# A change to a kernel

A Trainium2 kernel in Tile. Each change is traced through the code before it is run; then its result is given, and at the end why.

## The inputs

From the reference program:

~~~python
D_MODEL = 1024
BATCH = 1
SEQ = 512
DEPTH = 2
GRID_W = 64
CTX_LEN = 256
HEAD_DIM = 64
BLOCK = 128
WINDOW = 128
A_HEADS = 4
A_KV_HEADS = 2
B_HEADS = 4
B_KV_HEADS = 2
C_HEADS = 8
C_Q_RANK = 256
C_KV_RANK = 128
C_NOPE_DIM = 64
C_ROPE_DIM = 32
C_V_DIM = 64
D_MIX = (A_HEADS + B_HEADS) * HEAD_DIM + C_HEADS * C_V_DIM
D_FF = 4 * D_MODEL
ROPE_THETA = 10000.0
NORM_EPS = 1e-6
NEG_INF = -1e30
DEEPNORM_ALPHA = (2 * DEPTH) ** 0.25
DEEPNORM_BETA = (8 * DEPTH) ** -0.25
IN_SPLITS = (A_HEADS * HEAD_DIM, A_KV_HEADS * HEAD_DIM, A_KV_HEADS * HEAD_DIM,
             B_HEADS * HEAD_DIM, B_KV_HEADS * HEAD_DIM, B_KV_HEADS * HEAD_DIM,
             C_Q_RANK, C_KV_RANK, C_ROPE_DIM)
IN_OFFSETS = tuple(int(o) for o in np.cumsum(IN_SPLITS)[:-1])
D_IN = int(sum(IN_SPLITS))
F32 = jnp.float32
N_EVEN = (DEPTH + 1) // 2
N_ODD = DEPTH // 2
N_MOD = 6
ATT_WIDTH = D_MODEL // 2
HY_WIDTH = D_MODEL - ATT_WIDTH
ATT_V_DIM = 128
ATT_HEADS = ATT_WIDTH // ATT_V_DIM
def setup_inputs(seed=0):
    out = dict(first_inputs(seed))
    for name, value in second_inputs(seed + 1).items():
        if name != "x":
            out[name + "_2"] = value
    return out
def setup_inputs(seed=0):
    import zlib
    import numpy as np
    out = dict(_drawn_inputs(seed))
    spreads = {}
    factors = {'ctx': 7.382,
     'c_ctx': 2.763,
     'b_mod': 6.613,
     'sink_a': 64.0,
     'q_norm_b': 8.0,
     'k_norm_b': 8.0,
     'mla_q_norm': 8.0,
     'mla_kv_norm': 8.0,
     'w_uq': 5.301,
     'w_uk': 5.691,
     'norm1_g_2': 2.803,
     'mix_b_in_2': 4.504,
     'mix_b_out_2': 46.427,
     'lam_q1_2': 4.934,
     'lam_q2_2': 8.0,
     'lam_k2_2': 8.0,
     'subln_g_2': 21.622,
     'hy_conv_b_2': 8.0,
     'hy_pos_b1_2': 6.779,
     'hy_freq1_2': 8.0,
     'hy_pos_b2_2': 5.454,
     'hy_freq2_2': 8.0,
     'pool_scale_2': 28.977,
     'norm2_g_2': 6.854}
    for name, (base, spread) in spreads.items():
        noise = np.random.default_rng([zlib.crc32(name.encode()), seed]).standard_normal(out[name].shape)
        drawn = base * np.exp(spread * noise) if base else spread * noise
        out[name] = jnp.asarray(drawn.astype(out[name].dtype))
    for name, factor in factors.items():
        out[name] = (out[name] * factor).astype(out[name].dtype)
    return out
~~~

## The kernel

This version passes the check below. Parts that the changes do not touch are left out, as marked.

~~~python
import math
from collections import deque
from contextlib import ExitStack
import numpy as np
import concourse.bass as bass
import concourse.tile as tile
from concourse import mybir
from concourse._compat import with_exitstack
F32 = mybir.dt.float32
F32R = mybir.dt.float32r
BF16 = mybir.dt.bfloat16
AF = mybir.ActivationFunctionType
ALU = mybir.AluOpType
AX = mybir.AxisListType
SEQ, CTX, D, FF = 512, 256, 1024, 4096
T = SEQ + CTX
# ... lines 17 to 51 left out
class Stream:
# ... lines 53 to 83 left out
    def get(self, ahead=True):
        i = self.n_get
        self.n_get += 1
        self.convert(i + 1)
        self.load(i + 1 + self.ahead)
        if ahead:
            self.convert(i + 2)
        return self.conv.pop(i)
class SideStream:
# ... lines 93 to 102 left out
    def get(self):
        while len(self.raw) < 3 and self.n < len(self.pieces):
            self.load()
        return self.raw.popleft()
class Packer:
    def __init__(self, k, width, dtype=F32R, name="pk"):
        self.k, self.width, self.dtype, self.name = k, width, dtype, name
        self.per = 1536 // width
        self.left, self.slots = [], []
    def take(self):
        if not self.left:
            t = self.k.B([self.per, self.width], self.dtype, self.name)
            self.slots.append(t)
            self.left = [t[:, i, :] for i in range(self.per)]
        return self.left.pop(0)
    def pair(self):
        return self.take(), self.take()
class LayerNorm:
    def __init__(self, k, z, c0, c1):
        self.k, self.z, self.c0, self.c1, self.n = k, z, c0, c1, c1 - c0
# ... lines 123 to 138 left out
        nc.scalar.copy(out=mean, in_=pm[:, 0:n])
# ... lines 140 to 159 left out
    def __init__(self, k, z, c0, c1, first=FIRST):
        self.k, self.z, self.c0, self.c1, self.n, self.first = k, z, c0, c1, c1 - c0, first
        self.s = k.norm_space(self.n)
        self.ps = None
# ... lines 164 to 192 left out
    def __init__(self, k, passes, spans, slots, v, y, blk, pair, c0=0, masks=(), sink=None, zero=None, nq=1):
        self.k, self.passes, self.spans, self.slots, self.v, self.y = k, passes, spans, slots, v, y
        self.blk, self.pair, self.c0, self.masks, self.sink, self.zero, self.nq = blk, pair, c0, masks, sink, zero, nq
# ... lines 196 to 207 left out
        ps = self.passes(self.blk)
# ... lines 209 to 293 left out
        nc.scalar.copy(out=tmp[r0:r0 + 64, :], in_=acc[64:128, 0:256])
# ... lines 295 to 331 left out
class Kernel:
    def __init__(self, ctx, tc, a, out):
        self.tc, self.nc, self.a, self.out = tc, tc.nc, a, out
        P = lambda name, **kw: ctx.enter_context(tc.tile_pool(name=name, **kw))
        self.const = P("const", bufs=1)
        self.ws = P("ws", bufs=2)
        self.wm = P("wm", bufs=2)
        self.wc = P("wc", bufs=2)
# ... lines 340 to 342 left out
        self.sm = P("sm", bufs=12)
# ... lines 344 to 354 left out
        self.ps2, self.ps1 = (self.banks.enter_context(self.tc.tile_pool(name=n, bufs=b, space=bass.MemoryType.PSUM))
                              for n, b in (("ps2", pairs), ("ps1", singles)))
    def B(self, shape, dtype=F32R, name="b"):
        n = int(np.prod(shape))
        assert n <= 1536
        v = self.b.tile([128, 1536], dtype, name=name, tag="b")[:, 0:n]
        if len(shape) == 2:
            v = v.rearrange("p (a b) -> p a b", a=shape[0])
        elif len(shape) == 3:
            v = v.rearrange("p (a b c) -> p a b c", a=shape[0], b=shape[1])
        return v
    def Tm(self, name="t", dtype=F32, n=T):
        return self.t.tile([128, n], dtype, name=name, tag="t")
    def P2(self, name="p2"):
        return self.ps2.tile([128, 1024], F32, name=name, tag="p2")
    def P1(self, name="p1"):
        return self.ps1.tile([128, 512], F32, name=name, tag="p1")
    def S2(self, name="s2"):
        return self.yt.tile([128, 16], F32, name=name, tag="yt")
    def S1(self, name="s1", n=1):
        return self.sm.tile([128, 8], F32, name=name, tag="sm")[:, 0:n]
# ... lines 376 to 400 left out
        for _ in gen:
# ... lines 402 to 424 left out
        for _ in range(n):
# ... lines 426 to 459 left out
        ps = self.P2("bc")
# ... lines 461 to 466 left out
        nc.scalar.copy(out=self.sbc[:, slot, :], in_=ps)
# ... lines 468 to 472 left out
        for row, slot in vecs:
# ... lines 474 to 480 left out
        tiles = list(tiles)
# ... lines 482 to 498 left out
        for row, slot in vecs:
# ... lines 500 to 510 left out
    def fold(self, slot, row, gsh, gsc, gname, bname):
        nc = self.nc
        sc = self.mods[:, row, gsc * 8:gsc * 8 + 8]
# ... lines 514 to 521 left out
    def rstd(self, ps, v, out, y, scale=1.0, e=0):
# ... lines 523 to 536 left out
    def split(self, hi, lo, src, scale=None):
        nc = self.nc
        if scale is None:
            nc.scalar.copy(out=hi, in_=src)
            nc.vector.tensor_tensor(out=lo, in0=src, in1=hi.bitcast(F32), op=ALU.subtract)
        else:
            nc.scalar.activation(out=hi, in_=src, func=AF.Copy, scale=scale)
            nc.vector.scalar_tensor_tensor(out=lo, in0=src, scalar=scale, in1=hi.bitcast(F32), op0=ALU.mult, op1=ALU.subtract)
    def dma(self, out, in_):
        self.nc.sync.dma_start(out=out.bitcast(F32), in_=in_.bitcast(F32))
    def proj(self, W, h, ranges, mid=None):
        wh, wl = W.get()
        ps = self.P2("pj")
# ... lines 550 to 555 left out
    def raw_proj(self, W, h, ranges, dst, mid=None):
        ps = self.proj(W, h, ranges, mid)
# ... lines 558 to 560 left out
    def early_proj(self, W, h, dsts, between=None):
# ... lines 562 to 569 left out
        for _, ps, rs, dst in jobs:
# ... lines 571 to 589 left out
        for _ in range(HN[self.layer][0]):
# ... lines 591 to 595 left out
        for _ in range(HN[self.layer][1]):
# ... lines 597 to 600 left out
        py = self.P1("rot")
        nc.tensor.matmul(py, lhsT=self.ones[perm], rhs=x, start=True, stop=True)
# ... lines 603 to 646 left out
        nc.scalar.copy(out=u[q, 512:T], in_=p[0:32, 512:T])
        self.split(kr[q, 0, :], kr[q, 1, :], u[q, :])
        yield
    def projections(self, W, h, qr, l, between=None):
        self.layer = l
        N = qr[-1][1]
        B = self.B
# ... lines 654 to 692 left out
        ws = [tuple(t[:, (k % 4) * 256:(k % 4) * 256 + 256] for t in (w0, w1)[k // 4]) for k in range(8)]
# ... lines 694 to 703 left out
    def v_tokens(self, hs, ws, nk, outs):
        nc = self.nc
        for g in range(3):
            ps = self.P1("vp")
            for i in range(2):
                tk = slice((2 * g + i) * 128, (2 * g + i) * 128 + 128)
                o = ps[:, i * 256:(i + 1) * 256]
                for k in range(nk):
                    wh, wl = ws[k]
# ... lines 713 to 723 left out
    def c_pair(self, wq, wkv, cq, ckv, kr, j, qs, ks, ranges):
        nc = self.nc
        N = ranges[-1][1]
# ... lines 727 to 788 left out
    def fc1_piece(self, W, h, groups, pk, sides=(), n=1):
        ws = [W.get(ahead=n == 1 or i == 0) for i in range(n)]
        acts = [pk.pair() for _ in range(n)]
        pss = [self.P2("f1") for _ in range(n)]
        for i, (c0, c1) in enumerate(groups):
# ... lines 794 to 797 left out
            for k in range(8):
                for (wh, wl), ps in zip(ws, pss):
                    s = slice(k * 128, k * 128 + 128)
                    rs = [(c0, c1)] if c1 <= 512 or c0 >= 512 else [(c0, 512), (512, c1)]
                    self.mm3(ps, wh[:, s], wl[:, s], *h[k], rs, k == 0, k == 7)
                    for side in sides[i + 1:]:
                        self.adv(side)
        c0, c1 = groups[0][0], groups[-1][1]
        for act, ps in zip(acts, pss):
# ... lines 807 to 809 left out
    def fc2_piece(self, W, acts, z, gs, m0):
        nc = self.nc
        wh, wl = W.get()
        rngs = [r for r, _ in gs]
        for mi in range(2):
            ps = self.P2("f2")
            for k in range(4):
                s = slice((k * 2 + mi) * 128, (k * 2 + mi) * 128 + 128)
                self.mm3(ps, wh[:, s], wl[:, s], *acts[k], rngs, k == 0, k == 3)
# ... lines 819 to 821 left out
    def last_pass(self, W, acts, nk, mper, z, gs, groups, norm, finish, key, late=0, each=None, before=None):
        nc, held, steps = self.nc, HELD[key], ADV[key]
        lns = [norm(rng) for rng in groups]
        full = [r for r, _ in gs]
        def mms(ps, piece, mi, rngs, ks):
            wh, wl = piece
            for k in ks:
                s = slice((k * mper + mi) * 128, (k * mper + mi) * 128 + 128)
                self.mm3(ps, wh[:, s], wl[:, s], *acts[k], rngs, k == 0, k == nk - 1)
# ... lines 831 to 840 left out
        while p < np - held:
            first = late and p == 0
            ws = [W.get(ahead=not first)]
            if first:
                ws.append(W.get(ahead=False))
            jobs = [(w, (p + i) * mper + mi, mi, self.P2("op")) for i, w in enumerate(ws) for mi in range(mper)]
# ... lines 847 to 850 left out
            for w, m, mi, ps in jobs:
                add(ps, m, full)
                if each is not None:
                    each()
            p += len(ws)
        if before is not None:
            before()
        W.convert(W.n_get + 4)
        ws = [W.get(ahead=False) for _ in range(held)]
        sides = []
        for rng in groups:
            for i, w in enumerate(ws):
# ... lines 863 to 871 left out
    def mlp(self, W, h, z, gs, groups, sides, norm, finish, g2):
        full = [(groups[0][0], groups[-1][1])]
        prev = None
        for c in range(8):
            pk = Packer(self, 512 if full[0][1] <= 512 else T, name="act")
# ... lines 877 to 887 left out
            if prev is not None:
# ... lines 889 to 894 left out
    def modulated(self, h, m, c0, c1, src, G, Bc, dve=False):
        nc = self.nc
        x = self.Tm("h32")[:, 0:c1 - c0]
        (nc.vector if dve else nc.gpsimd).tensor_scalar(out=x, in0=src, scalar1=G, scalar2=Bc, op0=ALU.mult, op1=ALU.add)
        self.split(h[m][0][:, c0:c1], h[m][1][:, c0:c1], x)
    def normed(self, h, m, rng, z, r, slot):
        nc = self.nc
        x = self.Tm("h32")[:, 0:rng[1] - rng[0]]
        hi, lo = (t[:, rng[0]:rng[1]] for t in h[m])
        B = self.dcol(slot + 1, m)
        nc.vector.scalar_tensor_tensor(out=x, in0=z, scalar=self.dcol(slot, m), in1=r, op0=ALU.mult, op1=ALU.mult)
        nc.scalar.activation(out=hi, in_=x, func=AF.Identity, bias=B)
        nc.vector.scalar_tensor_tensor(out=lo, in0=x, scalar=B, in1=hi.bitcast(F32), op0=ALU.add, op1=ALU.subtract)
    def residual(self, m, z, r, slot, after=None):
        nc = self.nc
        def f():
            nc.gpsimd.tensor_tensor(out=z, in0=z, in1=r, op=ALU.mult)
            nc.gpsimd.tensor_scalar(out=z, in0=z, scalar1=self.dcol(slot, m), scalar2=self.dcol(slot + 1, m), op0=ALU.mult, op1=ALU.add)
            if after is not None:
# ... lines 914 to 918 left out
    def mod_products(self, ps, piece, i):
        for kk in range(2):
            k = 2 * i + kk
            q = slice(32 * (k % 4), 32 * (k % 4) + 32)
            self.nc.tensor.matmul(ps[q, :], lhsT=self.svp[:, k, :], rhs=piece[:, kk, :], start=k < 4, stop=k >= 4)
    def mod_fold(self, ps, g):
        nc = self.nc
        row = self.Tm("row")[:, 0:512]
        nc.scalar.copy(out=row, in_=ps)
        for j in range(4):
            nc.tensor.matmul(ps[:, 2 * j:2 * j + 2], lhsT=row[:, j * 128:j * 128 + 128], rhs=self.sel, start=True, stop=True)
# ... lines 930 to 956 left out
    def start1(self):
        nc, a = self.nc, self.a
        raw = {}
        xs = [self.B([2, T], F32, "x") for _ in range(4)]
        W = self.W
# ... lines 962 to 966 left out
        def load_g(g):
            raw[g] = [self.B([2, 512], F32, "wn") for _ in range(4)]
            for i, t in enumerate(raw[g]):
# ... lines 970 to 981 left out
        pk = Packer(self, T, name="h")
        h = [pk.pair() for _ in range(8)]
# ... lines 984 to 993 left out
        def scale(b):
# ... lines 995 to 997 left out
        held = [self.p.tile([128, 1024], F32, name="held", tag="p")[:, 0:1] for _ in range(2)]
        last = self.wc.tile([128, 1024], F32, name="held", tag="wh")[:, 0:1]
# ... lines 1000 to 1004 left out
        scale(0)
        for t in (*first, *held):
            nc.vector.tensor_tensor(out=self.S1("held"), in0=t[:, 0:1], in1=h[3][1][:, 0:1].bitcast(F32), op=ALU.add)
# ... lines 1008 to 1012 left out
        scale(4)
        nc.vector.tensor_tensor(out=self.S1("held"), in0=last, in1=h[7][1][:, 0:1].bitcast(F32), op=ALU.add)
    def layer1(self, l, h, W, between=None):
# ... lines 1016 to 1024 left out
        def ycols(kt, r0, c0, n=256):
            if y[kt // 2] is None:
                y[kt // 2] = self.B([2, T], F32, "y")
# ... lines 1028 to 1064 left out
        def prepare(p):
            if p % 2 == 0:
                self.wq, self.wkv = W.get(ahead=False), W.get(ahead=False)
                vs[p], vs[p + 1] = self.B([6, 2, 128], F32R, "vc"), self.B([6, 2, 128], F32R, "vc")
                wv = tuple(t[:, 256:512] for t in self.wkv)
                yield from self.v_tokens([(ckv[:, 0, :], ckv[:, 1, :])], [wv], 1, (vs[p], vs[p + 1]))
            for i in range(2):
                qs[2 * p + i] = self.B([2, T], F32R, "qc")
                ks[2 * p + i] = self.B([2, T], F32R, "kc")
# ... lines 1074 to 1093 left out
        def fill(i):
            next(rest, None)
            if l == 0 and i >= MODS and i % 10 in (0, 2) and "l0.m2" not in self.done:
# ... lines 1097 to 1113 left out
        N = qr[-1][1]
        pk = Packer(self, N, name="ya")
        for kt in range(8):
            acts.append(pk.pair())
            self.split(*acts[kt], y[kt // 2][:, kt % 2, 0:N])
# ... lines 1119 to 1125 left out
        def each():
            for _ in range(OSTEP):
                if "l0.m2" not in self.done:
                    self.step(self.bg)
        groups = [(0, 256), (256, 512)] + ([] if last else [(512, 768)])
        hn, hpk = [None] * 8, Packer(self, N, name="hn")
        def finish(rng, ln):
            ctxg = rng[0] >= 512
            s = 2 if ctxg else 0
            def f(m, t, r):
                if hn[m] is None:
                    hn[m] = hpk.pair()
# ... lines 1138 to 1147 left out
    def load_R(self, src, n, scale=None, bias=None):
        nc = self.nc
        pk = Packer(self, n, F32, "R")
        R = [pk.take() for _ in range(8)]
        for m, r in enumerate(R):
            nc.sync.dma_start(out=r, in_=src[:, m, 0:n])
            if scale is not None:
                nc.gpsimd.tensor_scalar(out=r, in0=r, scalar1=scale, scalar2=1.0, op0=ALU.mult, op1=ALU.mult)
            if bias is not None:
# ... lines 1157 to 1159 left out
    def block1(self):
        nc, a = self.nc, self.a
        W = self.W = Stream(self, *a["stream"], 1)
# ... lines 1163 to 1169 left out
        self.tags |= {"l0.g1", "l0.m2"}
        bg.append(self.mod_groups(range(4, 10), {5: "l0.g1", 9: "l0.m2"}))
# ... lines 1172 to 1175 left out
        bg.append(J(a["wmod0"], range(40, 48), both0, "l0.g2", "bmod0"))
        bg.append(J(a["wmod1"], range(0, 16), [(2, 0), (3, 1)], "l1.m1", "bmod1"))
        bg.append(J(a["wmod1"], range(16, 24), [(2, 0)], "l1.g1", "bmod1"))
        bg.append(J(a["wmod1"], range(24, 40), [(2, 0)], "l1.m2", "bmod1"))
        bg.append(J(a["wmod1"], range(40, 48), [(2, 0)], "l1.g2", "bmod1"))
# ... lines 1181 to 1186 left out
        for l in range(2):
# ... lines 1188 to 1190 left out
            h2, hpk = [None] * 8, Packer(self, T, name="h")
            state = {}
            def finish(rng, ln, l=l, last=last, h2=h2, hpk=hpk, z=z):
                if last:
                    return self.to_block2(rng, ln, z, h2, hpk)
                if rng[0] == 0:
                    self.need("l1.m1")
# ... lines 1198 to 1202 left out
                def f(m, t, r):
                    if h2[m] is None:
                        h2[m] = hpk.pair()
# ... lines 1206 to 1209 left out
            if last:
                hpk = Packer(self, 512, name="a")
# ... lines 1212 to 1215 left out
            for i, _ in enumerate(self.side):
# ... lines 1217 to 1239 left out
    def context_job(self):
        nc, a = self.nc, self.a
        t0, t1 = self.B([6, 256], F32, "c2"), self.B([2, 256], F32, "c2")
# ... lines 1243 to 1254 left out
        W = SideStream(self, [a["mixk"][hd][:, h * 512:h * 512 + 512] for hd in range(4) for h in range(2)])
        for hd in range(4):
            ps = self.P1("ck")
            for h in range(2):
                w = W.get()
# ... lines 1260 to 1262 left out
            X = self.Tm("ckx")
            nc.scalar.activation(out=X[:, 0:256], in_=ps[:, 0:256], func=AF.Identity, bias=self.col("mixbk", hd), scale=1.0)
            kt = self.B([2, 256], F32R, "ckk")
# ... lines 1266 to 1269 left out
        for _ in range(VPRE):
# ... lines 1271 to 1274 left out
    def context_values(self, x):
        nc, a = self.nc, self.a
        W = SideStream(self, [a["mixv"][i][:, h * 512:h * 512 + 512] for i in range(4) for h in range(2)])
        vb = self.B([512], F32, "vb")
        nc.sync.dma_start(out=vb, in_=a["vbias"])
        for _ in range(VPRE):
            W.load()
            yield
        for g in range(2):
            ps = self.P2("cv")
            for i in range(4):
                w = W.get()
# ... lines 1287 to 1292 left out
            xs = self.Tm("cvx")
            for t in range(2):
                nc.vector.tensor_tensor(out=xs[:, t * 256:t * 256 + 256], in0=ps[:, 512 * t:512 * t + 256], in1=vb[:, g * 256:g * 256 + 256], op=ALU.add)
            v = self.B([2, 2, 256], F32R, "cvv")
            xv = xs[:, 0:512].rearrange("p (t h d) -> p h t d", t=2, h=2)
            for h in range(2):
                hi, lo = (v[:, h, q, :].rearrange("p (t d) -> p t d", t=2) for q in range(2))
                self.split(hi, lo, xv[:, h])
            self.dma(a["vctx"][:, 2 * g:2 * g + 2, :, :], v)
# ... lines 1302 to 1304 left out
    def stack_key(self, x, d):
        nc = self.nc
        for c in range(2):
            own, oth = slice(64 * c, 64 * c + 64), slice(64 - 64 * c, 128 - 64 * c)
            nc.scalar.copy(out=d[c][own], in_=x[own])
            nc.vector.tensor_tensor(out=d[c][oth], in0=x[own], in1=d[c][own].bitcast(F32), op=ALU.subtract)
    def stack_query(self, x, d, e):
        nc = self.nc
        for c in range(2):
            own, oth = slice(64 * c, 64 * c + 64), slice(64 - 64 * c, 128 - 64 * c)
            hi = d[c][own].bitcast(F32)
            nc.scalar.activation(out=d[c][own], in_=x[own], func=AF.Copy, scale=SC64)
            nc.scalar.activation(out=e[c][oth], in_=x[own], func=AF.Copy, scale=SC64)
            nc.vector.scalar_tensor_tensor(out=d[c][oth], in0=x[own], scalar=SC64, in1=hi, op0=ALU.mult, op1=ALU.subtract)
            nc.vector.scalar_tensor_tensor(out=e[c][own], in0=x[own], scalar=SC64, in1=hi, op0=ALU.mult, op1=ALU.subtract)
    def sine(self, ps, b, f, out):
        nc = self.nc
        q = slice(0, 64)
        x, n = self.Tm("sx")[q, 0:512], self.Tm("sn")[q, 0:512]
# ... lines 1324 to 1335 left out
    def filter_job(self):
        nc, a = self.nc, self.a
        z, fw = self.Tm("fz"), self.Tm("fw")
        nc.sync.dma_start(out=z[0:33, 0:512], in_=a["fz"])
        nc.sync.dma_start(out=fw[0:64, 0:128], in_=a["fw12"])
        ps = self.P1("fh")
        nc.tensor.matmul(ps[0:64, :], lhsT=fw[0:33, 0:64], rhs=z[0:33, 0:512], start=True, stop=True)
        hdn = self.B([2, 512], F32, "fhd")
        self.sine(ps, "fb1", "ff1", hdn[0:64, 0, :])
        for _ in range(LAG):
            yield
        ps = self.P1("fh")
        nc.tensor.matmul(ps[0:64, :], lhsT=fw[0:64, 64:128], rhs=hdn[0:64, 0, :], start=True, stop=True)
        self.sine(ps, "fb2", "ff2", hdn[0:64, 1, :])
        w3, dl = self.B([1024], F32, "fw3"), self.B([512], F32, "fdl")
        nc.sync.dma_start(out=w3[0:64, :], in_=a["fw3"])
        nc.sync.dma_start(out=dl, in_=a["fdelta"])
        for _ in range(LAG):
            yield
        F = SideStream(self, [a["dftf"][par][:, m * 512:m * 512 + 512] for par in range(2) for m in (1, 0)])
        tt = nc.vector.tensor_tensor
        for par in range(2):
            pk = Packer(self, 512, F32, "fpq")
            P, Q = [], []
            for k in range(2):
                ps = self.P2("ft")
                lt = hdn[0:64, 1, par + 256 * k:256 * k + 256:2]
                for d in range(2):
                    nc.tensor.matmul(ps[:, d * 512:d * 512 + 512], lhsT=lt, rhs=w3[0:64, d * 512:d * 512 + 512], start=True, stop=True)
                e, ha, hb = (self.Tm("fe")[:, 0:512] for _ in range(3))
                P.append(pk.take())
                Q.append(pk.take())
                nc.scalar.activation(out=e, in_=dl, func=AF.Exp, scale=self.col("fnegt", 2 * par + k))
                tt(out=ha, in0=ps[:, 0:512], in1=e, op=ALU.mult)
                tt(out=hb, in0=ps[:, 512:1024], in1=e, op=ALU.mult)
                if par == 0 and k == 0:
                    nc.vector.memset(hb[0:1, :], 0.0)
                nc.gpsimd.tensor_tensor(out=P[k], in0=ha, in1=hb, op=ALU.add)
                nc.gpsimd.tensor_tensor(out=Q[k], in0=ha, in1=hb, op=ALU.subtract)
                yield
            def spec(w, X, ft):
                ps = self.P1("fs")
                for k in range(2):
# ... lines 1379 to 1417 stand in the diff
    def to_block2(self, rng, ln, z, h, pk):
        nc, c0, c1 = self.nc, rng[0], rng[1]
        if c0 == 0:
            self.need("b0.m1")
            self.fold(12, 4, 0, 1, "n1g0", None)
        rms = RmsNorm(self, z, c0, c1, 0)
        def f(m, t, r):
            nc.vector.tensor_tensor(out=t, in0=t, in1=r, op=ALU.mult)
            if m % 2:
                nc.gpsimd.tensor_scalar(out=t, in0=t, scalar1=self.col("ln2g1", m), scalar2=self.col("ln2b1", m), op0=ALU.mult, op1=ALU.add)
            else:
                nc.scalar.activation(out=t, in_=t, func=AF.Identity, scale=self.col("ln2g1", m), bias=self.col("ln2b1", m))
# ... lines 1430 to 1434 left out
    def rms_apply(self, h, pk, rng, slot):
        nc, c0, c1 = self.nc, rng[0], rng[1]
        def f(m, t, r):
            if h[m] is None:
                h[m] = pk.pair()
            self.normed(h, m, rng, t, r, slot)
        return f
    def conv3(self, ps, j, out):
        nc = self.nc
        p = self.Tm("cp")
        nc.gpsimd.memset(p[:, 0:514:513], 0.0)
        nc.scalar.activation(out=p[:, 1:513], in_=ps[:, 0:512], func=AF.Identity, bias=self.col("mixbh", j), scale=1.0)
# ... lines 1447 to 1449 left out
    def early_pass(self, W, acts, z, gs):
        nc = self.nc
        rngs = [(c, min(c + 256, b)) for (a, b), _ in gs for c in range(a, b, 256)]
        for p in range(4):
            wh, wl = W.get()
            for mi in range(2):
                m = 2 * p + mi
                for c0, c1 in rngs:
                    ps = self.P1("eo")
                    for k in range(4):
                        s = slice((k * 2 + mi) * 128, (k * 2 + mi) * 128 + 128)
                        self.mm3(ps[:, 0:c1 - c0], wh[:, s], wl[:, s], *(t[:, c0:c1] for t in acts[k]), [(0, c1 - c0)], k == 0, k == 3)
# ... lines 1462 to 1465 left out
    def mixer(self, W, h, gs):
        nc, a = self.nc, self.a
        nc.scalar.dma_start(out=self.tab[:, 0:2, :], in_=a["tab2"].rearrange("p (a b) -> p a b", a=2))
        upk = Packer(self, 512, F32, "u")
        u = [upk.take() for _ in range(4)]
        for c in range(4):
            self.conv3(self.proj(W, h, XR), 8 + c, u[c])
            o = self.Tm("co")[:, 0:512]
# ... lines 1474 to 1476 left out
        pk = Packer(self, 512, name="U")
        for par in range(2):
            for k in range(2):
                ps = self.P1("ut")
                for c in range(4):
                    nc.tensor.transpose(ps[:, c * 128:c * 128 + 128], u[c][:, par + 256 * k:256 * k + 256:2], self.ident)
                U[par, k] = pk.pair()
                self.split(*U[par, k], ps)
        for c in range(4):
# ... lines 1486 to 1507 stand in the diff
            X = self.Tm("kx")
            nc.scalar.activation(out=X[:, 0:512], in_=ps[:, 0:512], func=AF.Identity, bias=self.col("mixbk", hd), scale=1.0)
            self.rotate(X, 3)
            kt = self.B([2, T], F32R, "k2")
            self.dma(kt[:, :, 512:T], a["kctx"][:, hd, :, :])
            self.stack_key(X[:, 0:512], [kt[:, c, 0:512] for c in range(2)])
            K.append(kt)
        def value(g):
            w0 = W.get()
            w1 = W.get(ahead=False)
            v = [self.B([2, 6, 128], F32R, "v2") for _ in range(2)]
            for i in range(2):
                self.dma(v[i][:, :, 4:6, :], a["vctx"][:, 2 * g + i, :, :].rearrange("p q (t d) -> p q t d", t=2))
            ps = self.P2("vp")
            vb = self.Tm("vb")
            nc.sync.dma_start(out=vb[:, 0:256], in_=a["vbias"][:, g * 256:g * 256 + 256])
            for t in range(4):
                tk, o = slice(t * 128, t * 128 + 128), ps[:, t * 256:t * 256 + 256]
                for k in range(8):
                    (wh, wl), s = (w0, w1)[k // 4], slice((k % 4) * 256, (k % 4) * 256 + 256)
                    xh, xl = h[k]
                    nc.tensor.matmul(o, lhsT=xh[:, tk], rhs=wh[:, s], start=k == 0, stop=False)
                    nc.tensor.matmul(o, lhsT=xh[:, tk], rhs=wl[:, s], start=False, stop=False)
                    nc.tensor.matmul(o, lhsT=xl[:, tk], rhs=wh[:, s], start=False, stop=k == 7)
            for b in range(2):
                x = self.Tm("vx")
                for t in range(2):
                    nc.vector.tensor_tensor(out=x[:, t * 256:t * 256 + 256], in0=ps[:, (2 * b + t) * 256:(2 * b + t) * 256 + 256], in1=vb[:, 0:256], op=ALU.add)
                xv = x[:, 0:512].rearrange("p (t h d) -> p h t d", t=2, h=2)
                for i in range(2):
                    self.split(v[i][:, 0, 2 * b:2 * b + 2, :], v[i][:, 1, 2 * b:2 * b + 2, :], xv[:, i])
            V.extend(v)
        def query(hd, pk):
            ps = self.proj(W, h, XR)
            X = self.Tm("qx")
            nc.scalar.activation(out=X[:, 0:512], in_=ps[:, 0:512], func=AF.Identity, bias=self.col("mixbq", hd), scale=1.0)
            self.rotate(X, 3)
            v = [pk.take() for _ in range(4)]
            self.stack_query(X[:, 0:512], v[0:2], v[2:4])
            Qs.append(v)
# ... lines 1548 to 1560 stand in the diff
        for _ in chain:
            pass
        lm = self.Tm("lam")
        nc.sync.dma_start(out=lm[:, 0:256], in_=a["lam"])
        lam = self.const.tile([128, 4], F32, name="lamb")
        for i in range(2):
            s = slice(128 * i, 128 * i + 64), slice(128 * i + 64, 128 * i + 128)
            nc.vector.scalar_tensor_tensor(out=lm[:, s[0]], in0=lm[:, s[0]], scalar=1.0, in1=lm[:, s[1]], op0=ALU.mult, op1=ALU.mult,
                                           accum_out=lam[:, i:i + 1])
        nc.scalar.activation(out=lam[:, 0:2], in_=lam[:, 0:2], func=AF.Exp)
        nc.vector.scalar_tensor_tensor(out=lam[:, 2:3], in0=lam[:, 1:2], scalar=-LAM0, in1=lam[:, 0:1], op0=ALU.add, op1=ALU.subtract)
        nc.vector.tensor_scalar(out=lam[:, 3:4], in0=self.col("subln"), scalar1=1.0 - LAM0, scalar2=None, op0=ALU.mult)
        apk = Packer(self, 512, name="att")
        acts, heads, units = [None] * 4, {}, []
        def post(hd):
# ... lines 1576 to 1579 left out
            self.rstd(ps, v, r, self.Tm("sy")[:, 0:512], 8.0, 1)
            nc.vector.scalar_tensor_tensor(out=o, in0=o, scalar=lam[:, 3:4], in1=r, op0=ALU.mult, op1=ALU.mult)
            acts[hd] = apk.pair()
            self.split(*acts[hd], o)
        for hd in range(4):
            for pr in range(2):
                box = [None]
                def out(acc, hd=hd, pr=pr):
                    if pr == 0:
                        heads[hd] = self.B([3, 512], F32, "ho")
                    nc.scalar.copy(out=heads[hd][:, 0, 256 * pr:256 * pr + 256], in_=acc)
                    if pr == 1:
                        post(hd)
                for blk in range(2):
                    prev = None
                    for c in range(2):
                        def passes(b, hd=hd, pr=pr, c=c):
                            s = slice(256 * pr + 128 * b, 256 * pr + 128 * b + 128)
# ... lines 1598 to 1601 left out
        def hyena_out():
            hy, hpk = [], Packer(self, 512, name="hy")
            for c in range(4):
                o = self.Tm("hyr")[:, 0:512]
                nc.sync.dma_start(out=o, in_=a["hy"][:, c, :])
                hy.append(hpk.pair())
                self.split(*hy[c], o)
# ... lines 1609 to 1613 left out
            yield from self.early_pass(W, hy, box[0], gs)
        def fill(i):
            if i == EARLY:
                box[1] = hyena_out()
            if i >= EARLY:
                next(box[1], None)
        self.attend(units, fill, LAG2, HOLD2, ATT2, ORD2)
        self.drain(box[1])
        return acts, box[0]
    def hyena_chain(self, W, S, u):
# ... lines 1624 to 1650 stand in the diff
                ps = self.P1("iv")
                cs = slice(c * 128, c * 128 + 128)
                for par in range(2):
                    o = ps[:, par * 256:par * 256 + 256]
                    for m in range(2):
                        gh, gl = G[2 * par + m]
                        s = slice(par * 512 + m * 256, par * 512 + m * 256 + 256)
                        nc.tensor.matmul(o, lhsT=gh[:, cs], rhs=wh[:, s], start=m == 0, stop=False)
                        nc.tensor.matmul(o, lhsT=gl[:, cs], rhs=wh[:, s], start=False, stop=False)
                        nc.tensor.matmul(o, lhsT=gh[:, cs], rhs=wl[:, s], start=False, stop=m == 1)
                uv = u[c].rearrange("p (t b) -> p b t", b=2)
                pv = ps.rearrange("p (b t) -> p b t", b=2)
                if ft == 0:
# ... lines 1664 to 1666 left out
                x0 = self.Tm("x0")[:, 0:512]
# ... lines 1668 to 1670 left out
    def bands(self):
        nc, out = self.nc, []
        for g in range(4):
            raw = self.wm.tile([128, 1024], F32, name="wm", tag="wm")
            nc.sync.dma_start(out=raw[:, 0:832], in_=self.a["band"][g])
            t = self.B([848], F32R, "band")
            nc.scalar.copy(out=t[:, 0:832], in_=raw[:, 0:832])
            for h, c in ((0, 0), (1, 416 + 248)):
                nc.vector.tensor_tensor(out=t[:, 832 + 8 * h:840 + 8 * h], in0=raw[:, c:c + 8], in1=t[:, c:c + 8].bitcast(F32), op=ALU.subtract)
            out.append(t)
        return out
    def pool_mix(self, ws, ah, t, pk):
        nc = self.nc
        ps = self.P2("pm")
        tk = slice(t * 128, t * 128 + 128)
        for g in range(4):
            wh, wl = ws[g // 2]
            o = ps[:, g * 256:g * 256 + 256]
            for k in range(2):
                s = slice((g % 2) * 512 + k * 256, (g % 2) * 512 + k * 256 + 256)
                xh, xl = ah[2 * g + k]
                nc.tensor.matmul(o, lhsT=xh[:, tk], rhs=wh[:, s], start=k == 0, stop=False)
                nc.tensor.matmul(o, lhsT=xl[:, tk], rhs=wh[:, s], start=False, stop=False)
                nc.tensor.matmul(o, lhsT=xh[:, tk], rhs=wl[:, s], start=False, stop=k == 1)
        out = []
        for i in range(2):
            out.append(pk.pair())
            self.split(*out[i], ps[:, i * 512:i * 512 + 512])
        return out
    def pool_half(self, v, band, h, m):
        nc = self.nc
        ps = self.P1("pp")
        cs = slice((m % 4) * 128, (m % 4) * 128 + 128)
# ... lines 1704 to 1708 left out
        for i, (x, b, o0, n) in enumerate(jobs):
            nc.tensor.matmul(ps[:, o0:o0 + n], lhsT=x[:, cs], rhs=b, start=i == 0, stop=i == len(jobs) - 1)
        return ps
    def block2(self, h):
        nc, a, W = self.nc, self.a, self.W
        halves = [(0, 256), (256, 512)]
        norm = lambda z: lambda rng: RmsNorm(self, z, *rng)
        gsel = lambda row, g: lambda m: self.mod(row, g, m)
        gs = [((0, 512), gsel(4, 2))]
        acts, z = self.mixer(W, h, gs)
        hn, hpk = [None] * 8, Packer(self, 512, name="hn")
# ... lines 1720 to 1723 left out
        ah, apk, bands = [None] * 8, Packer(self, 512, name="ah"), []
# ... lines 1725 to 1733 left out
        vpk, v = Packer(self, 512, name="vt"), []
        self.drain(self.sides[0])
        ws = [W.get(ahead=False), W.get(ahead=False)]
        for t in range(4):
            if t == 2:
                self.drain(self.sides[1])
            v.append(self.pool_mix(ws, ah, t, vpk))
# ... lines 1741 to 1743 left out
        hn, hpk = [None] * 8, Packer(self, 512, name="hn")
        sides = []
        for h, rng in enumerate(halves):
# ... lines 1747 to 1756 left out
        def finish2(rng, nm):
            c0, c1 = rng
            ends = (2, 5, 7)
            def f(m, t, r):
                if c0 and m == 0:
                    for i in FINP:
                        zz = z(i)[:, c0:c1]
                        nc.scalar.activation(out=zz, in_=zz, func=AF.Copy, scale=self.col("finalg", i))
# ... lines 1765 to 1773 left out
        for _ in self.side:
            pass
def _rope(n_freq):
    row = np.repeat(np.arange(SEQ // 64, dtype=np.float32), 64)
    col = np.tile(np.arange(64, dtype=np.float32), SEQ // 64)
    inv = (np.float32(10000.0) ** (-np.arange(n_freq, dtype=np.float32) / np.float32(n_freq))).astype(np.float32)
    ang = np.concatenate([row[:, None] * inv, col[:, None] * inv], axis=-1).astype(np.float32)
# ... lines 1781 to 1786 left out
def host(inp):
# ... lines 1788 to 1825 left out
    add("fnegt", np.stack([-tl[par + 256 * k:256 * k + 256:2] for par in range(2) for k in range(2)], 1))
# ... lines 1827 to 1867 left out
    arr["mixk"] = np.stack([tile128(512 + 128 * i) for i in range(4)])
    arr["mixq"] = np.stack([tile128(128 * i) for i in range(4)])
    v = w[:, 1024:1536].reshape(2, 4, 128, 2, 256).transpose(3, 0, 2, 1, 4)
    arr["mixv"] = np.ascontiguousarray(v).reshape(4, 128, 1024)
# ... lines 1872 to 1892 left out
    for par in range(2):
        t = 2 * np.arange(256) + par
# ... lines 1895 to 1898 left out
    arr["dftf"] = np.stack([np.concatenate([m.reshape(2, 128, 256).transpose(1, 0, 2).reshape(128, 512) for m in mats[par]], 1) for par in range(2)])
    wf = np.full((256, 1), 2.0 ** -8)
    wf[0] = 2.0 ** -9
    inv = [(m.T * wf).reshape(2, 128, 256) for par in range(2) for m in mats[par]]
    arr["dfti"] = np.stack([np.concatenate([m[ft] for m in inv], 1) for ft in range(2)])
# ... lines 1904 to 1906 left out
    axis = np.where((r % 64 < 32)[:, None], (np.arange(SEQ) // 64)[None, :], (np.arange(SEQ) % 64)[None, :]).astype(np.float32)
    an = (axis * iv[r % 16][:, None]).astype(np.float32)
    arr["tab2"] = np.concatenate([np.cos(an), np.sin(an) * np.where(r % 32 < 16, -1.0, 1.0).astype(np.float32)[:, None]], 1)
# ... lines 1910 to 1912 left out
    sign = np.where(r % 32 < 16, -1.0, 1.0).astype(np.float32)
    tc = np.where(r[:, None] < 64, cos32.T[r % 16], sin32.T[r % 16] * sign[:, None])
    sg = np.where(r % 64 < 32, -1.0, 1.0).astype(np.float32)
# ... lines 1916 to 1919 left out
    ml = np.where(r[None, :] < r[:, None], NEG, 0.0)
    mr = np.where(r[None, :] > r[:, None], NEG, 0.0)
# ... lines 1922 to 1925 left out
def stream(ap):
# ... lines 1927 to 1930 left out
            if c:
                out += [ap[f"{n2}{l}"][4 * (c - 1) + i] for i in range(4)]
        return out + [ap[f"{n2}{l}"][28 + i] for i in range(4)]
    out, narrow = [], set()
    for l in range(2):
        out += [ap[f"win{l}"][i] for i in range(12)]
        for g in range(2):
            out += [ap[f"wq{l}"][g], ap[f"wkv{l}"][g]]
        narrow |= set(range(len(out) - 6, len(out) + 1))
# ... lines 1940 to 1947 stand in the diff
    out += [ap["poolw"][i] for i in range(2)]
    out += mlp("mlp1", "mlp2", 1)
    return out, narrow
@with_exitstack
def network(ctx, tc, ap, layout, out):
    a = dict(ap)
    a["cols"], a["ncols"] = layout, ap["colpack"].shape[1]
# ... lines 1955 to 1961 stand in the diff
    h = k.block1()
    k.block2(h)
    k.banks.close()
def kernel(**inputs):
    import concourse.bacc as bacc
    from concourse.bass_utils import run_bass_kernel_spmd
    arrays, layout = host(inputs)
    nc = bacc.Bacc("TRN2", target_bir_lowering=False, num_devices=1)
    ap = {k: nc.dram_tensor(f"{k}_in", v.shape, F32, kind="ExternalInput").ap() for k, v in arrays.items()}
# ... lines 1971 to 1976 left out
~~~

## The check

Each version is built for the chip and then run in the instruction-level simulator with its race detector on. The run must end, and the outputs must be finite and agree with the reference within bounds. A version can fail by a data race, a semaphore race, a deadlock, NaN or inf, wrong values, a read of memory that it has not written, or a refusal by the build. The simulator fills memory that was never written with NaN and refuses most reads of bytes that still belong to an earlier tile. Tile gives a tile its slot at its first write; tiles of one tag take their slots in the order in which the code first writes them, while other ready work may be reordered; a deadlock over slots is found when the kernel is built.

## Change 1, to the kernel above

~~~diff
--- before.py
+++ after.py
@@ -1379,39 +1379,51 @@
                     s = slice(k * 256 + ft * 128, k * 256 + ft * 128 + 128)
                     nc.tensor.matmul(ps, lhsT=w[:, s], rhs=X[k], start=k == 0, stop=k == 1)
                 return ps
-            def put(t, *where):
-                for ft, i in where:
-                    nc.sync.dma_start(out=a["spec"][:, ft, i, :], in_=t[:, 0:512])
+            def put(t, ft, i):
+                nc.sync.dma_start(out=a["spec"][:, ft, i, :], in_=t)
+            def pair(t, ft, i, r=None):
+                e, d = (self.Tm("fpd")[:, 0:512] for _ in range(2))
+                nc.sync.dma_start(out=e, in_=a["spec"][:, ft, 8 + i // 2, :])
+                tt(out=d, in0=e, in1=t, op=ALU.subtract)
+                tt(out=e, in0=e, in1=t, op=ALU.add)
+                for j, x in enumerate((e, d)):
+                    put(x, ft, i + j)
+                    if r is not None:
+                        nc.sync.dma_start(out=a["spec"][1:128, ft, 4 + j, :], in_=x[1:128, :])
+                        nc.sync.dma_start(out=a["spec"][0:1, ft, 4 + j, :], in_=r)
             for _ in range(FLAG):
                 yield
             sin = F.get()
-            row = self.B([512], F32, "frow")
+            if par == 0:
+                rows = self.B([3, 512], F32, "frow")
             for ft in range(2):
                 ps = spec(sin, Q, ft)
-                t = self.Tm("fsn")
-                nc.scalar.copy(out=t[:, 0:512], in_=ps)
+                t = self.Tm("fsn")[:, 0:512]
+                nc.scalar.activation(out=t, in_=ps, func=AF.Copy, scale=0.5)
                 if ft == 0:
                     if par == 1:
-                        nc.scalar.copy(out=row[0:1, :], in_=ps[0:1, :])
-                    nc.vector.memset(t[0:1, 0:512], 0.0)
-                put(t, (ft, 2 + par))
+                        for i, sc in ((1, 0.5), (2, -0.5)):
+                            nc.scalar.activation(out=rows[0:1, i, :], in_=ps[0:1, :], func=AF.Copy, scale=sc)
+                            nc.sync.dma_start(out=a["spec"][0:1, 0, 5 + i, :], in_=rows[0:1, i, :])
+                    nc.vector.memset(t[0:1, :], 0.0)
+                if par == 0:
+                    put(t, ft, 9)
+                else:
+                    pair(t, ft, 2)
                 yield
             if par == 0:
                 ps = spec(sin, P, 0)
-                nc.scalar.copy(out=row[0:1, :], in_=ps[0:1, :])
+                nc.scalar.activation(out=rows[0:1, 0, :], in_=ps[0:1, :], func=AF.Copy, scale=0.5)
                 yield
             cos = F.get()
             for ft in range(2):
                 ps = spec(cos, P, ft)
-                t = self.Tm("fcs")
-                nc.scalar.copy(out=t[:, 0:512], in_=ps)
-                put(t, (ft, par))
-                if ft == 0:
-                    for i, sc in (((4, 1.0),) if par == 0 else ((5, -1.0), (6, 1.0))):
-                        t = self.Tm("fcs")
-                        nc.scalar.copy(out=t[:, 0:512], in_=ps)
-                        nc.scalar.activation(out=t[0:1, 0:512], in_=row[0:1, :], func=AF.Copy, scale=sc)
-                        put(t, (0, i))
+                t = self.Tm("fcs")[:, 0:512]
+                nc.scalar.activation(out=t, in_=ps, func=AF.Copy, scale=0.5)
+                if par == 0:
+                    put(t, ft, 8)
+                else:
+                    pair(t, ft, 0, rows[0:1, 0, :] if ft == 0 else None)
                 yield
         self.done.add("filt")
         yield
@@ -1486,22 +1498,26 @@
             o = self.Tm("co")[:, 0:512]
             self.conv3(self.proj(W, h, XR), c, o)
             nc.sync.dma_start(out=a["x0"][:, c, :], in_=o)
-        spk = Packer(self, 512, F32, "sp")
+        spk = upk
         S = {}
-        for par in range(2):
-            wh, wl = W.get()
-            for ft in range(2):
-                for m in range(2):
+        ws = [W.get(), W.get()]
+        for ft in range(2):
+            for m in range(2):
+                pss = []
+                for par, (wh, wl) in enumerate(ws):
                     ps = self.P1("us")
                     for k in range(2):
                         s = slice(m * 512 + k * 256 + ft * 128, m * 512 + k * 256 + ft * 128 + 128)
                         self.mm3(ps, wh[:, s], wl[:, s], *U[par, k], [(0, 512)], k == 0, k == 1)
-                    S[ft, m, par] = spk.take()
-                    nc.scalar.copy(out=S[ft, m, par], in_=ps)
+                    pss.append(ps)
+                e = self.Tm("ue")[:, 0:512]
+                nc.scalar.copy(out=e, in_=pss[0])
+                for i, op in enumerate((ALU.add, ALU.subtract)):
+                    S[ft, m, i] = spk.take()
+                    nc.vector.tensor_tensor(out=S[ft, m, i], in0=e, in1=pss[1], op=op)
         self.need("filt")
         chain = self.hyena_chain(W, S, u)
         nextc = lambda: next(chain, None)
-        nextc()
         K, V, Qs = [], [], []
         def key(hd):
             ps = self.proj(W, h, XR)
@@ -1548,13 +1564,13 @@
         self.need("ctx2")
         key(0)
         key(1)
+        key(2)
         nextc()
-        key(2)
+        nextc()
         key(3)
+        value(0)
         nextc()
-        value(0)
         value(1)
-        nextc()
         qpk = Packer(self, 512, name="q2")
         for hd in range(4):
             query(hd, qpk)
@@ -1624,27 +1640,35 @@
         nc, a = self.nc, self.a
         for ft in range(2):
             kpk = Packer(self, 512, F32, "ka")
-            A = []
-            for i in range(7 if ft == 0 else 4):
-                A.append(kpk.take())
-                nc.sync.dma_start(out=A[i], in_=a["spec"][:, ft, i, :])
-            ke, ko, se, so = A[0:4]
-            k5, k6, k7 = A[4:7] if ft == 0 else (ke, ko, ko)
-            Ce, Co, Se, So = (S[ft, m, par] for m in range(2) for par in range(2))
+            A = [kpk.take() for _ in range(8 if ft == 0 else 4)]
+            for i, t in enumerate(A):
+                r = slice(0, 128 if i < 6 else 1)
+                nc.sync.dma_start(out=t[r], in_=a["spec"][r, ft, i, :])
+            kp, km, sp, sm = A[0:4]
+            c1, d1 = A[4:6] if ft == 0 else (kp, km)
+            (P, M), (Q, N) = ([S[ft, m, i] for i in range(2)] for m in range(2))
+            tt = nc.vector.tensor_tensor
             gpk = Packer(self, 512, name="gh")
-            G = []
-            for terms in (((Ce, ke, 0), (Se, se, 1), (Co, ko, 0), (So, so, 1)),
-                          ((Ce, se, 0), (Se, k5, 0), (Co, so, 0), (So, k6, 0)),
-                          ((Ce, ko, 0), (Se, so, 1), (Co, ke, 0), (So, se, 1)),
-                          ((Ce, so, 0), (Se, k7, 0), (Co, se, 0), (So, k5, 0))):
-                t = self.Tm("gt")[:, 0:512]
-                nc.vector.tensor_tensor(out=t, in0=terms[0][0], in1=terms[0][1], op=ALU.mult)
-                for x, k, neg in terms[1:]:
-                    q = self.Tm("gq")[:, 0:512]
-                    nc.gpsimd.tensor_tensor(out=q, in0=x, in1=k, op=ALU.mult)
-                    nc.vector.tensor_tensor(out=t, in0=t, in1=q, op=ALU.subtract if neg else ALU.add)
-                G.append(gpk.pair())
-                self.split(*G[-1], t)
+            G = [gpk.pair() for _ in range(4)]
+            for j, (terms, op) in enumerate((
+                (((P, kp, Q, sp), (M, km, N, sm)), ALU.subtract),
+                (((P, sp, Q, c1), (M, sm, N, d1)), ALU.add),
+            )):
+                (h0, l0), (h1, l1) = G[j], G[2 + j]
+                t, q = [], []
+                for i, (x, k, y, l) in enumerate(terms):
+                    t.append(self.Tm("gt")[:, 0:512])
+                    q.append(self.Tm("gq")[:, 0:512])
+                    tt(out=t[i], in0=x, in1=k, op=ALU.mult)
+                    if ft == 0 and j == 1:
+                        nc.gpsimd.tensor_tensor(out=t[i][0:1, :], in0=(N, Q)[i][0:1, :], in1=A[6 + i][0:1, :], op=ALU.mult)
+                    tt(out=q[i], in0=y, in1=l, op=ALU.mult)
+                    tt(out=t[i], in0=t[i], in1=q[i], op=op)
+                g = q[0]
+                tt(out=g, in0=t[0], in1=t[1], op=ALU.add)
+                tt(out=t[1], in0=t[0], in1=t[1], op=ALU.subtract)
+                self.split(h0, l0, g)
+                self.split(h1, l1, t[1])
             yield
             wh, wl = W.get()
             for c in range(4):
@@ -1940,8 +1964,8 @@
         out += [ap[f"wout{l}"][m] for m in range(8)]
         out += mlp("fc1", "fc2", l)
     out += [ap["mixhy"][i] for i in range(12)] + [ap["dftf"][i] for i in range(2)]
-    out += [ap["mixk"][0], ap["mixk"][1], ap["dfti"][0], ap["mixk"][2], ap["mixk"][3], ap["dfti"][1]]
-    out += [ap["mixv"][i] for i in range(4)] + [ap["mixq"][i] for i in range(4)]
+    out += [ap["mixk"][i] for i in range(3)] + [ap["dfti"][0], ap["mixk"][3], ap["mixv"][0], ap["mixv"][1], ap["dfti"][1]]
+    out += [ap["mixv"][i] for i in (2, 3)] + [ap["mixq"][i] for i in range(4)]
     narrow |= set(range(len(out), len(out) + 5))
     out += [ap["mixout"][m] for m in range(8)]
     out += mlp("mlp1", "mlp2", 0)
@@ -1955,7 +1979,7 @@
     a["stream"] = stream(ap)
     dram = ctx.enter_context(tc.tile_pool(name="dram", bufs=1, space=bass.MemoryType.DRAM))
     for n, shape in (("xa", [128, 8, 512]), ("xb", [128, 8, 512]), ("x0", [128, 4, 512]), ("hy", [128, 4, 512]), ("kctx", [128, 4, 2, 256]),
-                     ("vctx", [128, 4, 2, 256]), ("spec", [128, 2, 7, 512])):
+                     ("vctx", [128, 4, 2, 256]), ("spec", [128, 2, 10, 512])):
         a[n] = dram.tile(shape, F32, name=n)
     k = Kernel(ctx, tc, a, out)
     k.setup()
~~~

### Trace

1. The hunks, in order.
- `filter_job`: `put` takes one row index. The new `pair` reads back `spec` row 8 or 9 and writes sums and differences to rows 0–3, and for ft 0 to rows 4–5. `rows` is one `[3, 512]` tag "b" tile made at par 0. Copies become Copy activations with scale 0.5.
- `mixer`: `spk = upk`. Both `dftf` pieces are held at once, two `P1` tiles are open together, and a "ue" tag "t" tile is added. The early `nextc()` is removed.
- Call order of `key`, `value` and `nextc`.
- `hyena_chain`: eight `A` tiles for ft 0, new products, and up to four "gt"/"gq" tiles per j.
- `stream`: order of mixk, dfti and mixv. The `spec` DRAM tile grows from 7 rows to 10.

2. Who writes each `spec` row that is read?
- Par 0: `put(t, ft, 9)` for sin and `put(t, ft, 8)` for cos, for both ft.
- Par 1: `pair(t, ft, 2)` reads `8 + 2 // 2 = 9` and writes rows 2 and 3. `pair(t, ft, 0, ...)` reads row 8 and writes rows 0 and 1.
- With `r` (ft 0 only): partitions 1–127 of rows 4 and 5 come from `x[1:128]`, and partition 0 comes from `rows[0:1, 0, :]`.
- `spec[0:1, 0, 5 + i, :]` with i = 1, 2 fills partition 0 of rows 6 and 7.
- Reader, ft 0: `slice(0, 128 if i < 6 else 1)` takes rows 0–5 in full and rows 6–7 on partition 0 only. For ft 1 it takes rows 0–3.
Every byte read has a writer. The largest index is 9, inside `[128, 2, 10, 512]`. The unwritten partitions of `A[6]` and `A[7]` are touched only through `[0:1, :]`.

3. Is `rows` written before use? Row 0 is written at par 0 after `spec(sin, P, 0)`. Rows 1 and 2 are written at par 1, ft 0, just before their DMAs. Row 0 is read at par 1 in the cos loop. The generator keeps the name across the par loop, and 3 × 512 = 1536 meets the assert in `B`. The accesses go through Tile tiles, SBUF and DRAM alike, so the read of row 8 after its write is a tracked dependency rather than a reliance on queue order. The Trainium skill's DMA page warns that queue order alone would not do.

4. Does the algebra hold for partitions above 0? Before: G0 = Ce·ke − Se·se + Co·ko − So·so and G2 = Ce·ko − Se·so + Co·ke − So·se. Now P, M = Ce ± Co and Q, N = Se ± So; kp, km = (ke ± ko)/2, and sp, sm likewise.
- t0 = P·kp − Q·sp and t1 = M·km − N·sm. P·kp + M·km = Ce·ke + Co·ko, and P·kp − M·km = Ce·ko + Co·ke. The sine part follows in the same way, so t0 + t1 = G0 and t0 − t1 = G2.
- j = 1: P·sp + Q·c1 and M·sm + N·d1 give G1 = Ce·se + Co·so + Se·ke + So·ko, and G3 by the difference.
`G[j], G[2 + j]` matches the later `G[2 * par + m]`.

5. Partition 0 of ft 0. Write a for the par 0 sine row of P and b for the par 1 sine row of Q. Before: k5 = a, k6 = −b, k7 = b and sine rows zero, so G1 = Se·a − So·b and G3 = Se·b + So·a. Now c1 = d1 = a/2, A[6] = b/2 and A[7] = −b/2. `(N, Q)[i]` gives t0 = N·b/2 + Q·a/2 and t1 = −Q·b/2 + N·a/2. The sum is (N−Q)b/2 + (Q+N)a/2 = −So·b + Se·a. The difference is (N+Q)b/2 + (Q−N)a/2 = Se·b + So·a. Both match. The overwritten product was with sp or sm, which are zero there because both sine tiles had `memset(t[0:1, :], 0.0)`.

6. Operand legality. `tensor_tensor(out=S[...], in0=e, in1=pss[1])` has one PSUM input. The Trainium skill's PSUM page allows VectorE at most one, and `e` is the SBUF copy of `pss[0]`. The GpSimd product touches only SBUF tiles, starting at partition 0. It overwrites row 0 of `t[i]` after a VectorE write and before a VectorE read, on one tile, so Tile orders the three.

7. Does the weight order agree with the calls? Calls: key 0, 1, 2; `nextc` (products for ft 0, up to the yield, no get); `nextc` (get, inverse, products for ft 1); key 3; value 0 (two gets); `nextc` (get); value 1 (two gets); four queries. The new list is mixk 0, 1, 2, dfti 0, mixk 3, mixv 0, 1, dfti 1, mixv 2, 3, mixq. They agree. This takes the chain to have one yield per ft; the old list and calls agree only with that, since dfti 1 preceded mixv 0. The length stays 14, so `narrow` is unmoved. `need("filt")` stands before the chain, and `need("ctx2")` before `key(0)`.

8. `ws = [W.get(), W.get()]`: can holding both pieces lock the conversion slots? The first get converts dftf 1; dftf 0 was already converted ahead by the get before it. The second, with `ahead` true, also converts mixk 0 ahead of the matmuls, while `wc` has `bufs=2`. If the conversion draws on that pool (its body is left out), it waits for a slot from dftf 0. The releasing matmuls need only dftf 0 and 1, U and P1 slots; none reads mixk 0 or a tile behind it in that tag. They are ready work and may go ahead of the waiting conversion. Other two-piece users pass `ahead=False`, which costs less waiting, but no cycle appears here.

9. `pss` holds two P1 tiles. Even with one slot, `scalar.copy(out=e, in_=pss[0])` depends only on the first tile, so its bank frees before the second is needed. No cycle.

10. Tag "b" slots. `upk` used 4 thirds, so two thirds remain; eight takes of S need those plus two new slots, one slot fewer than before. At the ft 0 products: h 6, u and S 4, K 3, ka 3 make 16. The third gh slot is first written by `G[3]`, after every read of `A`, so gh adds two while ka lives: 18. In the passing code, the queries before the last `proj` hold K 4, V 4, Q 4 and h 6, also 18. The pool size is left out, but this peak does not exceed one already met. In the filter, `rows` lives longer: hdn, w3, dl, two pk slots and `rows` make 6 at par 1, as par 0 already had.

11. Tag "t" slots: gt0, gq0, gt1, gq1 are alive together because `g = q[0]`, so four are needed, with nothing of `key` still open. The filter needs three (t, e, d), none held over a yield. `bufs` for that pool is left out. The filter's own e, ha, hb already took three at once. Four is a modest rise, and this remains the weaker point.

12. Rounding: halving is exact, and the sums and differences add only fp32 roundings, small beside the hi/lo products that follow.

13. Weighing. No fault was found on the printed lines. The riskiest new access is the partition-0 patch through `A[6]` and `A[7]`, closed by the `spec[0:1, 0, 5 + i, :]` writes and the algebra of step 5. The remaining doubt is slot deadlock, in the conversion ahead of step 8 or the four "t" tiles of step 11. The forecast is a pass.

Verdict before the run: it passes the check (chance of passing: 80 in 100).

### Result

The version passed the check. It also gave the right result on a Trainium2 chip.

## Why change 1 passed

A near version deadlocked:

~~~text
DeadlockException: Deadlock detected!
Tile gh_18056 (needed by I-18073, InstTensorTensor from kernel.py::1660) is waiting for a slot of tag 'b' of pool 'b' (bufs=21); all of that tag's slots are held by gh_18054, gh_18055, h_17054, h_17069, h_17089, h_17105, h_17120, h_17133, h_17146, h_17164, k2_17803, k2_17848, k2_17935, k2_17980, ka_18048, ka_18049, ns_16913, sp_17725, sp_17761, u_17190, u_17191.
Tile iv_18383 (needed by I-18384, InstMatmult from kernel.py::1680) is waiting for a slot of tag 'p1' of pool 'ps1' (bufs=2); all of that tag's slots are held by iv_18347, iv_18365.
[cut]
~~~

From that version to this one:

~~~diff
--- before.py
+++ after.py
@@ -1499,5 +1499,5 @@
             self.conv3(self.proj(W, h, XR), c, o)
             nc.sync.dma_start(out=a["x0"][:, c, :], in_=o)
-        spk = Packer(self, 512, F32, "sp")
+        spk = upk
         S = {}
         ws = [W.get(), W.get()]
@@ -1565,11 +1565,11 @@
         key(0)
         key(1)
+        key(2)
         nextc()
-        key(2)
+        nextc()
         key(3)
+        value(0)
         nextc()
-        value(0)
         value(1)
-        nextc()
         qpk = Packer(self, 512, name="q2")
         for hd in range(4):
@@ -1656,6 +1656,8 @@
             )):
                 (h0, l0), (h1, l1) = G[j], G[2 + j]
-                t, q = [x.bitcast(F32) for x in (l0, l1)], [x.bitcast(F32) for x in (h0, h1)]
+                t, q = [], []
                 for i, (x, k, y, l) in enumerate(terms):
+                    t.append(self.Tm("gt")[:, 0:512])
+                    q.append(self.Tm("gq")[:, 0:512])
                     tt(out=t[i], in0=x, in1=k, op=ALU.mult)
                     if ft == 0 and j == 1:
@@ -1663,5 +1665,5 @@
                     tt(out=q[i], in0=y, in1=l, op=ALU.mult)
                     tt(out=t[i], in0=t[i], in1=q[i], op=op)
-                g = self.Tm("gt")[:, 0:512]
+                g = q[0]
                 tt(out=g, in0=t[0], in1=t[1], op=ALU.add)
                 tt(out=t[1], in0=t[0], in1=t[1], op=ALU.subtract)
@@ -1963,6 +1965,6 @@
         out += mlp("fc1", "fc2", l)
     out += [ap["mixhy"][i] for i in range(12)] + [ap["dftf"][i] for i in range(2)]
-    out += [ap["mixk"][0], ap["mixk"][1], ap["dfti"][0], ap["mixk"][2], ap["mixk"][3], ap["dfti"][1]]
-    out += [ap["mixv"][i] for i in range(4)] + [ap["mixq"][i] for i in range(4)]
+    out += [ap["mixk"][i] for i in range(3)] + [ap["dfti"][0], ap["mixk"][3], ap["mixv"][0], ap["mixv"][1], ap["dfti"][1]]
+    out += [ap["mixv"][i] for i in (2, 3)] + [ap["mixq"][i] for i in range(4)]
     narrow |= set(range(len(out), len(out) + 5))
     out += [ap["mixout"][m] for m in range(8)]
~~~

The tightest place is tag "b" in `hyena_chain`. `per = 1536 // width` gives 3 takes a slot, so G's eight takes fill three gh slots; G[3] alone sits in the third.

In the near version `l1` and `h1` of G[3] were scratch. Its 21 holders are gh 2, h 8, k2 4, ka 2, ns 1, sp 2, u 2: all of `bufs=21`. Two ka tiles fit ft 1, whose `A` has four takes. The named InstTensorTensor, line 1660, is by the hunk header `tt(out=t[i], in0=x, in1=k, op=ALU.mult)` at j = 1, i = 1. It needs the third gh slot while it reads `sm`; `d1`, there `km`, is read later still. Both ka slots therefore stay held: a cycle.

Now `t.append(self.Tm("gt")[:, 0:512])` and its gq twin carry the scratch, so `self.split(h1, l1, t[1])` writes the third gh slot after every ka read. The key order leaves three k2 in both products, where the near version had two at ft 0 and four at ft 1. With ns still held (not run), ft 1 counts 20 before the third gh. ft 0 counts 8 + 3 + 4 + 3 + 2 + 1 = 21, where `spk = upk` gives the 4 instead of 5 and the freed ka serves the third gh. Which edit alone suffices is not run. The slot rule comes from the message and `Packer`.

The trace in hindsight. Step 10 decided it, through "first written by `G[3]`, after every read of `A`". Its totals that include h are false. "h 6" is 8: `Packer(self, T, name="h")` gives two takes a slot, and the message lists eight. "make 16" is then 18, or 19 with ns. "18" while ka lives is 20, or 21 with ns, the whole tag. The query peak "also 18" is 20. Both sums rise by the same two for h, but ns is shown held only at the products; if it is free by the queries, 21 exceeds 20. So the comparison with a peak already met is not shown, and the margin was missed.

Steps 8 and 11 rested on left-out `convert` and `bufs`; step 7 assumed one yield per ft. The pass settles that neither the conversions nor the four "t" tiles deadlock, and that the get order and partition-0 algebra hold.

To carry over. When packed output tiles double as scratch, find the first write of each slot and check whether the inputs' slots can be released before it, counting every holder against `bufs`.
